# A change to a kernel

A Trainium2 kernel in raw Bass. Each change is traced through the code before it is run; then its result is given, and at the end why.

## The inputs

From the reference program:

~~~python
D_MODEL = 1024
BATCH = 1
SEQ = 1024
DEPTH = 1
DEC_BATCH = 8
DEC_SEQ = 8
PAST_LEN = 2048
PAGE_SIZE = 128
N_HEADS = 8
QK_NOPE = 64
QK_ROPE = 32
V_HEAD = 64
Q_LORA = 384
KV_LORA = 256
D_ATTN = N_HEADS * V_HEAD
D_CONV = D_MODEL // 2
CONV_WIDTH = 31
D_MIX = D_ATTN + D_CONV
D_IN = Q_LORA + KV_LORA + QK_ROPE + 2 * D_CONV
N_MEM = 256
X_HEADS = 4
X_HEAD_DIM = D_MODEL // X_HEADS
D_FF = 2816
FFN_CONV_WIDTH = 3
ROPE_THETA = 10000.0
EPS = 1e-6
Q_BLOCK = 128
NEG_INF = -1e30
ATTN_SCALE = (QK_NOPE + QK_ROPE) ** -0.5
X_SCALE = X_HEAD_DIM ** -0.5
kernel_name = 'hymba_mla_conformer_memxattn_convglu_step'
~~~

The reference program's inputs, by name, type and shape:

~~~text
x_prompt: float32 [1, 1024, 1024]
x_sample: float32 [8, 8, 1024]
cache_kv_latent: float32 [1, 160, 128, 256]
cache_k_rope: float32 [1, 160, 128, 32]
cache_mem_k: float32 [1, 8, 256, 4, 256]
cache_mem_v: float32 [1, 8, 256, 4, 256]
state_conv: float32 [1, 8, 30, 512]
state_ffn_conv: float32 [1, 8, 2, 2816]
page_table: int32 [8, 16]
mem_prompt: float32 [1, 256, 1024]
w_in: float32 [1, 1024, 1696]
g_q_a: float32 [1, 384]
w_q_b: float32 [1, 384, 768]
g_kv_a: float32 [1, 256]
w_uk: float32 [1, 256, 8, 64]
w_uv: float32 [1, 256, 8, 64]
w_dw: float32 [1, 31, 512]
b_dw: float32 [1, 512]
g_cln: float32 [1, 512]
b_cln: float32 [1, 512]
w_out: float32 [1, 1024, 1024]
g_mem: float32 [1, 1024]
w_xq: float32 [1, 1024, 1024]
w_xk: float32 [1, 1024, 1024]
w_xv: float32 [1, 1024, 1024]
w_xo: float32 [1, 1024, 1024]
w_up: float32 [1, 1024, 5632]
w_fdw: float32 [1, 3, 2816]
b_fdw: float32 [1, 2816]
w_down: float32 [1, 2816, 1024]
g_pre_mix: float32 [1, 1024]
g_post_mix: float32 [1, 1024]
g_pre_x: float32 [1, 1024]
g_post_x: float32 [1, 1024]
g_pre_ffn: float32 [1, 1024]
g_post_ffn: float32 [1, 1024]
~~~

## The kernel

This version passes the check below. Parts that the changes do not touch are left out, as marked.

~~~python
from contextlib import ExitStack
import concourse.bass as bass
from concourse import mybir
P = 128
F32 = mybir.dt.float32
F32R = mybir.dt.float32r
I32 = mybir.dt.int32
ALU = mybir.AluOpType
ACT = mybir.ActivationFunctionType
AX_X = mybir.AxisListType.X
D_MODEL, SEQ, DEC_B, DEC_S = 1024, 1024, 8, 8
PAST, PAGE = 2048, 128
HEADS, NOPE, ROPE, VH = 8, 64, 32, 64
Q_LORA, KV_LORA, D_CONV, CONV_W = 384, 256, 512, 31
XH, XD, N_MEM = 4, 256, 256
D_FF, FFN_W = 2816, 3
EPS = 1e-6
SAMPLE = DEC_B * DEC_S
T = SEQ + SAMPLE
KD = D_MODEL // P
KQ, KC, KU, KF = Q_LORA // P, KV_LORA // P, D_CONV // P, D_FF // P
PAGES = PAST // PAGE
PARTS = P // PAGES
PER_ROW = PAGE // PARTS
QT = SEQ // P
SCALE = float(NOPE + ROPE) ** -0.5
X_SCALE = float(XD) ** -0.5
CHUNKS = [(0, 512), (512, 512), (1024, SAMPLE)]
CPAD, FPAD = CONV_W - 1, FFN_W - 1
DOWN_F = 4
# ... lines 31 to 49 left out
    def sem(what):
        made.append(ctx.enter_context(nc.semaphore(f"{stage}_{what}")))
        return made[-1]
# ... lines 53 to 72 left out
def norm_stage(nc, K, name, src, n_k, width, gain, dst, dim, add_to=None, center=False, bias=None, func=None,
               store=None, split=None, prefetch=False):
    chunks = CHUNKS if width == T else [(0, width)]
    with ExitStack() as ctx:
# ... lines 77 to 81 left out
        sem = semaphores(nc, ctx, name)
        summed, mean_ready, centered = sem("summed"), sem("mean_ready"), sem("centered")
# ... lines 84 to 87 left out
        total = region(K.ps, 0)[:, 0:width]
# ... lines 89 to 200 left out
def accumulate(nc, K, out, slot, hi, lo, first=True, last=True, tiles=range(KD), chunks=CHUNKS):
# ... lines 202 to 208 left out
def linear_stage(nc, K, name, dst, n_f, halves, src=None, last=True):
    n = n_f // 2
    hi, lo = halves
    with ExitStack() as ctx:
        sem = semaphores(nc, ctx, name)
        copied = [sem(f"copied{s}") for s in range(2)]
# ... lines 215 to 267 left out
        sem = semaphores(nc, ctx, "glu")
# ... lines 269 to 315 left out
        sem = semaphores(nc, ctx, "rope")
# ... lines 317 to 350 left out
def value_stage(nc, K):
    with ExitStack() as ctx:
        sem = semaphores(nc, ctx, "value")
        wuv_full, summed, copied = (sem(w)
# ... lines 355 to 360 left out
        def _(pe):
            pe.wait_ge(wuv_full, 16)
            for t in range(QT):
                if t >= 4:
                    pe.wait_ge(copied, t - 3)
# ... lines 366 to 368 left out
                mm.then_inc(summed, 1)
        @block.scalar
        def _(act):
            for t in range(QT):
                act.wait_ge(summed, t + 1)
                nc.scalar.activation(K.v[:, t, :], K.ps[:, t % 4, :], ACT.Identity).then_inc(copied, 1)
def prompt_attention_stage(nc, K):
    with ExitStack() as ctx:
        def sb(what, shape):
            return ctx.enter_context(nc.sbuf_tensor(f"mla_{what}", shape, F32))
        sem = semaphores(nc, ctx, "mla")
# ... lines 380 to 386 left out
        prob = sb("prob", [P, 2, SEQ])
        prob_t = sb("prob_t", [P, 2, SEQ])
        top = sb("top", [P, QT])
        neg_top = sb("neg_top", [P, QT])
        den = sb("den", [P, QT])
        inv = sb("inv", [P, QT])
        w_full, proj_done, nope_ready, rope_parts, q_ready, ql_done, ql_copied = (
            sem(x) for x in ("w_full", "proj_done", "nope_ready", "rope_parts", "q_ready", "ql_done", "ql_copied"))
        scored, masked, top_found, top_ready, exped, turned, turned_copied, summed, inv_ready, normed = (
            sem(x) for x in ("scored", "masked", "top_found", "top_ready", "exped", "turned", "turned_copied",
# ... lines 397 to 400 left out
        turn = K.ps[:, 4:6, :].rearrange("p a b -> p (a b)")
        ql_acc = K.ps[:, 6, 0:KC * SAMPLE].rearrange("p (l t) -> p l t", l=KC)
        def score(i):
            return K.ps[:, 2 * (i % 2):2 * (i % 2) + 2, :].rearrange("p a b -> p (a b)")[:, 0:(i + 1) * P]
# ... lines 405 to 411 left out
        def _(pe):
            with pe.Fori(0, HEADS) as h:
                def scores(i):
                    if i >= 2:
                        pe.wait_ge(exped, h * QT + i - 1)
# ... lines 417 to 420 left out
                    mm.then_inc(scored, 1)
                pe.wait_ge(w_full, h * 16 + 16)
                pe.wait_ge(exped, h * QT)
# ... lines 424 to 435 left out
                pe.wait_ge(normed, h * QT)
# ... lines 437 to 443 left out
                for i in range(QT):
                    pe.wait_ge(exped, h * QT + i + 1)
# ... lines 446 to 450 left out
                    mm.then_inc(turned, 1)
# ... lines 452 to 454 left out
                    if i >= 2:
                        pe.wait_ge(normed, h * QT + i - 1)
# ... lines 457 to 459 left out
                    mm.then_inc(summed, 1)
        @block.scalar
        def _(act):
            with act.Fori(0, HEADS) as h:
                def exp(i):
                    act.wait_ge(top_ready, h * QT + i + 1)
                    nc.scalar.activation(prob[:, i % 2, 0:(i + 1) * P], score(i), ACT.Exp, bias=neg_top[:, i:i + 1],
                                         scale=SCALE, accum_out=den[:, i:i + 1]).then_inc(exped, 1)
                act.wait_ge(proj_done, h + 1)
                nc.scalar.activation(qh[0:NOPE, :], q_acc[0:NOPE, :], ACT.Identity).then_inc(nope_ready, 1)
                nc.scalar.activation(K.kh[0:NOPE, 0:SEQ], k_acc, ACT.Identity).then_inc(nope_ready, 1)
                exp(0)
                exp(1)
                for i in range(QT):
                    act.wait_ge(turned, h * QT + i + 1)
                    if i >= 2:
                        act.wait_ge(summed, h * QT + i - 1)
# ... lines 477 to 481 left out
        def _(dve):
            with dve.Fori(0, HEADS) as h:
                def find_top(i):
                    n = h * QT + i + 1
                    diag = score(i)[:, i * P:(i + 1) * P]
                    dve.wait_ge(scored, n)
                    nc.vector.tensor_tensor(diag, diag, K.causal[:, :], ALU.add).then_inc(masked, 1)
                    dve.wait_ge(masked, n)
                    nc.vector.tensor_reduce(top[:, i:i + 1], score(i), AX_X, ALU.max).then_inc(top_found, 1)
                    dve.wait_ge(top_found, n)
                    nc.vector.tensor_scalar(neg_top[:, i:i + 1], top[:, i:i + 1], -SCALE, None, ALU.mult
                                            ).then_inc(top_ready, 1)
                def conv_taps(first, last):
                    base = h * (2 * CONV_W)
                    out_p, out_s = K.cv_prompt[:, bass.ds(h, 1), :], K.cv_sample[:, bass.ds(h * 4, 4), :]
                    for w in range(first, last):
                        in_p = K.u_prompt[:, bass.ds(h, 1), w:w + 512]
                        in_s = K.u_sample[:, bass.ds(h * 4, 4), w:w + DEC_S]
                        scale = K.vecs[:, bass.ds(h * CONV_W + (VEC_AT["w_dw"] + w), 1)]
                        if w == 0:
                            bias = K.vecs[:, bass.ds(h + VEC_AT["b_dw"], 1)]
# ... lines 503 to 526 left out
                for l in range(KC):
                    ins = nc.vector.tensor_copy(
                        K.qlat[:, l, :, bass.ds(h, 1), :].rearrange("p b a s -> p b (a s)"),
                        ql_acc[:, l, :].rearrange("p (b s) -> p b s", b=DEC_B))
                ins.then_inc(ql_copied, 1)
                find_top(0)
                find_top(1)
                for i in range(QT):
                    if i + 2 < QT:
                        find_top(i + 2)
                    conv_taps(7 + 3 * i, 10 + 3 * i)
                    dve.wait_ge(exped, h * QT + i + 1)
                    nc.vector.reciprocal(inv[:, i:i + 1], den[:, i:i + 1]).then_inc(inv_ready, 1)
                    dve.wait_ge(inv_ready, h * QT + i + 1)
                    dve.wait_ge(summed, h * QT + i + 1)
                    nc.vector.tensor_scalar(K.attn[:, i, bass.ds(h * VH, VH)], K.ps[:, 6 + i % 2, 0:VH],
                                            inv[:, i:i + 1], None, ALU.mult).then_inc(normed, 1)
def turn_attention_stage(nc, K):
    with ExitStack() as ctx:
        sem = semaphores(nc, ctx, "turn")
        turned, copied = (sem(w) for w in ("turned", "copied"))
        block = ctx.enter_context(nc.Block())
        @block.tensor
        def _(pe):
            for t in range(QT):
                if t >= 4:
                    pe.wait_ge(copied, t - 3)
                for f in range(4):
                    mm = nc.tensor.transpose(K.ps[:, t % 4, f * P:(f + 1) * P], K.attn[:, t, f * P:(f + 1) * P],
                                             K.ident[:, :])
                mm.then_inc(turned, 1)
        @block.vector
        def _(dve):
            for t in range(QT):
                dve.wait_ge(turned, t + 1)
                nc.vector.tensor_copy(K.mix[:, 0:4, t * P:(t + 1) * P],
                                      K.ps[:, t % 4, :].rearrange("p (f q) -> p f q", f=4)).then_inc(copied, 1)
def paged_attention_stage(nc, K):
    with ExitStack() as ctx:
        def sb(what, shape, dt=F32):
# ... lines 567 to 619 stand in the diff
                if b >= 2:
                    pool.wait_ge(attended, b - 1)
                pool.indirect_dma_start(
                    out=past[b % 2][:, :], out_offset=None, in_=K.A.cache,
                    in_offset=bass.IndirectOffsetOnAxis(ap=K.page_rows[:, b:b + 1], axis=0)
                ).then_inc(gathered[b % 2], 16)
        @block.sync
        def _(sp):
# ... lines 628 to 813 stand in the diff
        summed, copied = (sem(w) for w in ("summed", "copied"))
        block = ctx.enter_context(nc.Block())
        @block.tensor
        def _(pe):
            for j in range(HEADS // 2):
                for par in range(2):
                    for l in range(KC):
                        mm = nc.tensor.matmul(K.ps[:, j, par * SAMPLE:(par + 1) * SAMPLE],
                                              K.wuv[:, l, j * P:(j + 1) * P], K.olat[:, l, 2 * j + par, :],
                                              start=l == 0, stop=l == KC - 1)
                mm.then_inc(summed, 1)
        @block.vector
        def _(dve):
            for j in range(HEADS // 2):
                dve.wait_ge(summed, j + 1)
                for par in range(2):
                    rows = slice(par * VH, (par + 1) * VH)
                    nc.vector.tensor_copy(K.mix[rows, j, SEQ:T], K.ps[rows, j, par * SAMPLE:(par + 1) * SAMPLE])
def memory_stage(nc, K, halves, mem_k, mem_v):
    with ExitStack() as ctx:
        sem = semaphores(nc, ctx, "mem")
        hi, lo = halves
        base, used = K.pair, K.unit_used
        copied = [sem(f"copied{s}") for s in range(2)]
        stored = sem("stored")
        block = ctx.enter_context(nc.Block())
        @block.sync
        def _(sp):
            load_units(sp, K, KD - 1)
            sp.wait_ge(copied[0], KD)
            sp.dma_start(K.A.mem_k_t, mem_k[:, :, :]).then_inc(stored, 16)
            sp.wait_ge(copied[1], KD)
            sp.dma_start(K.A.mem_v_t, mem_v[:, :, :]).then_inc(stored, 16)
# ... lines 847 to 851 left out
        def _(pe):
            with pe.Fori(0, KD) as f:
                pe.wait_ge(K.split_done[0], f + (base + 1))
                pe.wait_ge(copied[0], f)
# ... lines 856 to 858 left out
                pe.wait_ge(copied[1], f)
# ... lines 860 to 868 left out
        def _(act):
            with act.Fori(0, KD) as f:
                act.wait_ge(used[0], f + (base + 1))
                nc.scalar.activation(mem_k[:, bass.ds(f, 1), :], K.ps[:, 0, 0:N_MEM], ACT.Identity
                                     ).then_inc(copied[0], 1)
        @block.vector
        def _(dve):
            with dve.Fori(0, KD) as f:
                dve.wait_ge(used[1], f + (base + 1))
                nc.vector.tensor_copy(mem_v[:, :, bass.ds(f * P, P)], K.ps[:, 1:3, 0:P]).then_inc(copied[1], 1)
    K.pair += KD
    K.fed += KD - 1
def prompt_cross_stage(nc, K, halves, mem_k, mem_v, xo, xq_sample):
    with ExitStack() as ctx:
        def sb(what, shape):
            return ctx.enter_context(nc.sbuf_tensor(f"xp_{what}", shape, F32))
        sem = semaphores(nc, ctx, "xp")
# ... lines 886 to 888 left out
        prob = sb("prob", [P, 2, N_MEM])
        prob_t = sb("prob_t", [P, 2, 2, 512])
        top, neg_top, den, inv = (sb(x, [P, QT]) for x in ("top", "neg_top", "den", "inv"))
        hi, lo = halves
        base, used = K.pair, K.unit_used
        q_copied, kept, scored, top_found, top_ready, exped, inv_ready, normed, turned, turned_copied, summed, out = (
            sem(x) for x in ("q_copied", "kept", "scored", "top_found", "top_ready", "exped", "inv_ready", "normed",
                             "turned", "turned_copied", "summed", "out"))
        block = ctx.enter_context(nc.Block())
        def turn(g):
            return K.ps[:, 2 * g:2 * g + 2, :]
        fed = feed(nc, K, block, XH, True)
        @block.tensor
        def _(pe):
            with pe.Fori(0, XH) as h:
                def scores(i):
                    if i >= 2:
                        pe.wait_ge(exped, h * QT + i - 1)
# ... lines 907 to 910 left out
                    mm.then_inc(scored, 1)
                pe.wait_ge(turned_copied, h * 2)
                pe.wait_ge(out, h * 4)
                for s in range(2):
                    pe.wait_ge(K.split_done[s], h + (base + 1))
                    accumulate(nc, K, region(K.ps, s), s, lambda k, at, n: hi[:, k, at:at + n],
                               lambda k, at, n: lo[:, k, at:at + n]).then_inc(used[s], 1)
# ... lines 918 to 920 left out
                for i in range(QT):
                    g = i // G
                    pe.wait_ge(normed, h * QT + i + 1)
# ... lines 924 to 926 left out
                    mm.then_inc(turned, 1)
                    if i + 2 < QT:
                        scores(i + 2)
                    if i % G == G - 1:
                        pe.wait_ge(turned_copied, h * 2 + g + 1)
                        for f in range(2):
# ... lines 933 to 937 left out
                            mm.then_inc(summed, 1)
        @block.scalar
        def _(act):
            with act.Fori(0, XH) as h:
                def exp(i):
                    act.wait_ge(top_ready, h * QT + i + 1)
                    if i >= 2:
                        act.wait_ge(turned, h * QT + i - 1)
                    nc.scalar.activation(prob[:, i % 2, :], K.ps[:, 6 + i % 2, 0:N_MEM], ACT.Exp,
                                         bias=neg_top[:, i:i + 1], scale=X_SCALE, accum_out=den[:, i:i + 1]
                                         ).then_inc(exped, 1)
                act.wait_ge(used[0], h + (base + 1))
                nc.scalar.activation(q[:, 0, :], region(K.ps, 0), ACT.Identity).then_inc(q_copied, 1)
# ... lines 951 to 954 left out
                for i in range(QT):
                    if i % G == G - 1:
                        act.wait_ge(turned, h * QT + i + 1)
                        g = i // G
                        nc.scalar.activation(prob_t[:, g, :, :], turn(g), ACT.Identity).then_inc(turned_copied, 1)
# ... lines 960 to 962 left out
        def _(dve):
            with dve.Fori(0, XH) as h:
                def find_top(i):
                    n = h * QT + i + 1
                    dve.wait_ge(scored, n)
                    nc.vector.tensor_reduce(top[:, i:i + 1], K.ps[:, 6 + i % 2, 0:N_MEM], AX_X, ALU.max
                                            ).then_inc(top_found, 1)
                    dve.wait_ge(top_found, n)
                    nc.vector.tensor_scalar(neg_top[:, i:i + 1], top[:, i:i + 1], -X_SCALE, None, ALU.mult
                                            ).then_inc(top_ready, 1)
# ... lines 973 to 978 left out
                for i in range(QT):
                    dve.wait_ge(exped, h * QT + i + 1)
                    nc.vector.reciprocal(inv[:, i:i + 1], den[:, i:i + 1]).then_inc(inv_ready, 1)
                    dve.wait_ge(inv_ready, h * QT + i + 1)
                    nc.vector.tensor_scalar(prob[:, i % 2, :], prob[:, i % 2, :], inv[:, i:i + 1], None, ALU.mult
                                            ).then_inc(normed, 1)
                    if i + 2 < QT:
                        find_top(i + 2)
                    if i % G == G - 1:
                        g = i // G
                        for f in range(2):
                            dve.wait_ge(summed, h * 4 + 2 * g + f + 1)
# ... lines 991 to 994 left out
def sample_cross_stage(nc, K, xo, xq_sample):
    with ExitStack() as ctx:
        def sb(what, shape):
            return ctx.enter_context(nc.sbuf_tensor(f"xs_{what}", shape, F32))
        sem = semaphores(nc, ctx, "xs")
        R = XH * DEC_S
# ... lines 1001 to 1004 left out
        prob = sb("prob", [R, 2, N_MEM])
        prob_t = sb("prob_t", [P, 2, 2, R])
        stats = sb("stats", [R, 2, 4])
        loaded = [sem(f"loaded{s}") for s in range(2)]
        cleared, staged, scored, top_found, top_ready, exped, inv_ready, normed, turned, turned_copied, summed, out = (
            sem(x) for x in ("cleared", "staged", "scored", "top_found", "top_ready", "exped", "inv_ready", "normed",
# ... lines 1011 to 1052 left out
        def _(act):
            act.wait_ge(cleared, 1)
            with act.Fori(0, DEC_B // 2) as i:
                for s in range(2):
# ... lines 1057 to 1064 left out
                    nc.scalar.activation(prob[:, s, :], K.ps[0:R, 4 * s, 0:N_MEM], ACT.Exp, bias=stats[:, s, 1:2],
                                         scale=X_SCALE, accum_out=stats[:, s, 2:3]).then_inc(exped, 1)
# ... lines 1067 to 1091 left out
def ffn_stage(nc, K, halves, y):
    hi, lo = halves
    STEPS = KF // 2
    with ExitStack() as ctx:
        def sb(what, shape, dt=F32):
            return ctx.enter_context(nc.sbuf_tensor(f"ffn_{what}", shape, dt))
        sem = semaphores(nc, ctx, "ffn")
# ... lines 1099 to 1101 left out
        last = sb("last", [P, KF, 1 + DEC_B, FPAD])
# ... lines 1103 to 1125 left out
        def _(pe):
# ... lines 1127 to 1133 left out
            def down(f, j, outs):
                pe.wait_ge(hid_made, f)
                for t in range(KD):
# ... lines 1137 to 1142 left out
                    mm = accumulate(nc, K, acc[t % 2], t // DOWN_F, lambda k, at, n: hid_hi[:, k, at:at + n],
                                    lambda k, at, n: hid_lo[:, k, at:at + n],
                                    tiles=[2 * (t % DOWN_F), 2 * (t % DOWN_F) + 1])
# ... lines 1146 to 1155 left out
            for t in range(KD):
# ... lines 1157 to 1162 left out
                accumulate(nc, K, acc[t % 2], t // DOWN_F, lambda k, at, n: hid_hi[:, k, at:at + n],
                           lambda k, at, n: hid_lo[:, k, at:at + n],
                           tiles=[2 * (t % DOWN_F), 2 * (t % DOWN_F) + 1]).then_inc(down_done, 1)
# ... lines 1166 to 1199 left out
        def _(dve):
            def up(f, j):
                dve.wait_ge(g_copied, f * 3 + 3)
                nc.vector.tensor_copy(last[:, bass.ds(f, 1), 0, :].rearrange("p a w -> p (a w)"),
                                      g_prompt[:, SEQ:]).then_inc(kept, 1)
                nc.vector.tensor_copy(last[:, bass.ds(f, 1), 1:, :].rearrange("p a b w -> p (a b) w"),
                                      g_sample[:, :, DEC_S:]).then_inc(kept, 1)
                for w in range(FFN_W):
                    scale = K.vecs[:, bass.ds(f * FFN_W + (VEC_AT["w_fdw"] + w), 1)]
                    in_p, in_s = g_prompt[:, w:w + SEQ], g_sample[:, :, w:w + DEC_S]
                    if w == 0:
                        dve.wait_ge(multiplied, f)
                        bias = K.vecs[:, bass.ds(f + VEC_AT["b_fdw"], 1)]
                        nc.vector.tensor_scalar(conv[:, 0:SEQ], in_p, scale, bias, ALU.mult, ALU.add
                                                ).then_inc(tap_done, 1)
                        nc.vector.tensor_scalar(conv_s, in_s, scale, bias, ALU.mult, ALU.add).then_inc(tap_done, 1)
# ... lines 1216 to 1225 left out
                nc.vector.tensor_tensor(hid[:, :], acc[1], conv[:, :], ALU.mult).then_inc(multiplied, 1)
# ... lines 1227 to 1230 left out
            def add_down(outs):
                for t in range(KD):
                    dve.wait_ge(down_done, outs + t + 1)
                    nc.vector.tensor_tensor(y[:, t, :], acc[t % 2], y[:, t, :], ALU.add).then_inc(added, 1)
# ... lines 1235 to 1252 left out
def build(nc, A):
    K = Names()
    K.A = A
    with ExitStack() as top:
        def sb(stack, name, shape, dt=F32, side="left"):
            return stack.enter_context(nc.sbuf_tensor(name, shape, dt, side=side))
        K.ps = top.enter_context(nc.psum_tensor("ps", [P, 8, 512], F32))
        K.s_load = top.enter_context(nc.semaphore("s_load"))
        K.unit_in, K.hi_done, K.split_done, K.unit_used = (
            [top.enter_context(nc.semaphore(f"{x}{s}")) for s in range(2)]
            for x in ("unit_in", "hi_done", "split_done", "unit_used"))
        K.may_split, K.may_fetch = (top.enter_context(nc.semaphore(x)) for x in ("may_split", "may_fetch"))
        K.pair = K.fed = 0
        K.x = sb(top, "x", [P, KD, T])
        K.raw = sb(top, "raw", [P, 2, KD * P])
        K.w_hi, K.w_lo = (sb(top, n, [P, 2, KD * P], F32R) for n in ("w_hi", "w_lo"))
        K.vecs = sb(top, "vecs", [P, N_VEC])
        K.ident, K.ones, K.causal = (sb(top, n, [P, P]) for n in ("ident", "ones", "causal"))
        K.pages, K.part, K.page_rows = (sb(top, n, [P, DEC_B], I32) for n in ("pages", "part", "page_rows"))
        K.eps = sb(top, "eps", [P, 1])
# ... lines 1273 to 1276 left out
                K.qlat = sb(mixer, "qlat", [P, KC * DEC_B, HEADS * DEC_S], F32, "right")[:, :, :].rearrange(
                    "p (l b) (h s) -> p l b h s", l=KC, h=HEADS)
                K.qpe = sb(mixer, "qpe", [P, DEC_B, HEADS * DEC_S], F32, "right")[:, :, :].rearrange(
                    "p b (h s) -> p b h s", h=HEADS)
# ... lines 1281 to 1316 left out
                K.olat = sb(mixer, "olat", [P, KC, HEADS, SAMPLE], F32, "right")
# ... lines 1318 to 1356 left out
                return 1
            norm_stage(nc, K, "post_ffn", y, KD, T, "g_post_ffn", K.x, D_MODEL, add_to=K.x, store=store_y)
OUTS = {
    "y_t": [P, KD, T], "kv_latent_t": [P, KC, T], "k_rope_t": [ROPE, T],
    "conv_prompt_t": [KU, P, CPAD], "conv_sample_t": [KU, P, DEC_B, CPAD],
    "ffn_state_t": [P, KF, 1 + DEC_B, FPAD], "mem_k_t": [P, KD, N_MEM], "mem_v_t": [P, 2, D_MODEL],
}
def kernel(**inputs):
    import numpy as np
    import concourse.bacc as bacc
    from concourse.bass_utils import run_bass_kernel_spmd
    a = {k: np.asarray(v) for k, v in inputs.items()}
    w = {k: v[0] for k, v in a.items() if k[0:2] in ("w_", "g_", "b_")}
    def by_feature(rows):
        return rows.reshape(rows.shape[0], -1, P).transpose(2, 1, 0)
    def tiles(m):
        k, f = m.shape
        return m.reshape(k // P, P, f // P, P).transpose(2, 1, 0, 3).reshape(f // P, P, k)
    def columns(v):
        return v.reshape(-1, P, int(v.size // v.shape[0])).transpose(1, 0, 2).reshape(P, -1)
    d = {}
    d["x_t"] = by_feature(np.concatenate([a["x_prompt"][0], a["x_sample"].reshape(SAMPLE, D_MODEL)]))
    d["mem_t"] = by_feature(a["mem_prompt"][0])
    twice = np.repeat(np.arange(KU), 2)
    per_feature = dict(w, w_fdw=w["w_fdw"].T,
                       w_dw=w["w_dw"].T.reshape(KU, P, CONV_W)[twice].reshape(-1, CONV_W),
                       b_dw=w["b_dw"].reshape(KU, P)[twice].reshape(-1))
    d["vecs"] = np.concatenate([columns(per_feature[n]) for n, _ in VEC_SIZES], axis=1)
    pos = np.concatenate([np.arange(SEQ), PAST + np.tile(np.arange(DEC_S), DEC_B)]).astype(np.float32)
    half = ROPE // 2
    inv = (np.float32(10000.0) ** (-np.arange(half, dtype=np.float32) / np.float32(half))).astype(np.float32)
    ang = (pos[None, :] * inv[:, None]).astype(np.float32)
    cos, sin = np.cos(ang), np.sin(ang)
# ... lines 1390 to 1398 stand in the diff
    cuts = np.cumsum([Q_LORA, KV_LORA, ROPE, D_CONV])
    wq, wc, wpe, wa, wb = np.split(w["w_in"], cuts, axis=1)
    glu = np.concatenate([x for k in range(KU) for x in (wb[:, k * P:(k + 1) * P], wa[:, k * P:(k + 1) * P])], axis=1)
    units = [tiles(np.concatenate([wq, wc, wpe, wpe, wpe, swapped(wpe), glu], axis=1)), tiles(w["w_out"]),
             np.stack([tiles(w["w_xk"]), tiles(w["w_xv"])], axis=1).reshape(2 * KD, P, D_MODEL),
             tiles(w["w_xq"]), tiles(w["w_xo"])]
    heads = w["w_q_b"].reshape(KQ, P, HEADS, NOPE + ROPE)
    heads = np.concatenate([heads, swapped(heads[..., NOPE:])], axis=-1).transpose(2, 1, 0, 3).reshape(HEADS, P, -1)
    uk = w["w_uk"].reshape(KC, P, HEADS, NOPE).transpose(2, 1, 0, 3).reshape(HEADS, P, -1)
    uk_t = w["w_uk"].transpose(1, 2, 0)
    d["w_head_t"] = np.concatenate([heads, uk, np.concatenate([uk_t, uk_t], axis=1)], axis=2)
    d["w_uv_t"] = w["w_uv"].reshape(KC, P, HEADS * VH).transpose(1, 0, 2)
    value, gate = np.split(w["w_up"], 2, axis=1)
    up = np.stack([tiles(gate), tiles(value)], axis=1)
    down = w["w_down"].reshape(KF // 2, 2, P, KD // DOWN_F, DOWN_F, P).transpose(0, 3, 2, 4, 1, 5)
    down = down.reshape(KF // 2, KD // DOWN_F, P, D_MODEL)
    units += [up[0], up[1]]
    for i in range(1, KF // 2):
        units += [up[2 * i], down[i - 1], up[2 * i + 1]]
    d["units"] = np.concatenate(units + [down[-1]])
    d["cache"] = np.concatenate([a["cache_kv_latent"][0].reshape(-1, PER_ROW * KV_LORA),
                                 a["cache_k_rope"][0].reshape(-1, PER_ROW * ROPE)], axis=1)
    d["pages"] = np.repeat(a["page_table"].T, PARTS, axis=0)
    d["cache_k_t"] = a["cache_mem_k"][0].reshape(DEC_B, N_MEM, KD, P).transpose(0, 3, 2, 1)
    d["cache_v_t"] = a["cache_mem_v"][0].reshape(DEC_B, 2, P, D_MODEL).transpose(0, 2, 1, 3)
    d["state_conv_t"] = a["state_conv"][0].reshape(DEC_B, CPAD, KU, P).transpose(2, 3, 0, 1)
    d["state_ffn_t"] = a["state_ffn_conv"][0].reshape(DEC_B, FPAD, KF, P).transpose(3, 2, 0, 1)
    nc = bacc.Bacc("TRN2", target_bir_lowering=False, num_devices=1)
    A, arrays = Names(), {}
    for name, arr in d.items():
        arr = np.ascontiguousarray(arr)
        arrays[f"in_{name}"] = arr
        A.__dict__[name] = nc.dram_tensor(f"in_{name}", arr.shape, mybir.dt.from_np(arr.dtype),
# ... lines 1432 to 1450 left out
~~~

## The check

Each version is built for the chip and then run in the instruction-level simulator with its race detector on. The run must end, and the outputs must be finite and agree with the reference within bounds. A version can fail by a data race, a semaphore race, a deadlock, NaN or inf, wrong values, a read of memory that it has not written, or a refusal by the build. The simulator fills memory that was never written with NaN and refuses most reads of bytes that still belong to an earlier tile.

## Change 1, to the kernel above

~~~diff
--- before.py
+++ after.py
@@ -567,53 +567,54 @@
             return ctx.enter_context(nc.sbuf_tensor(f"paged_{what}", shape, dt))
         sem = semaphores(nc, ctx, "paged")
         R = HEADS * DEC_S
-        TILES = PER_ROW
-        PER_BANK = 512 // P
-        GROUPS = TILES * KC // PER_BANK
+        BANK = 512 // P
+        GROUPS = PER_ROW * KC // BANK
         ROPE_AT = PER_ROW * KV_LORA
+        ACT_GROUPS, DVE_GROUPS = [0, 1, 2, GROUPS - 1, GROUPS], list(range(3, GROUPS - 1))
         past = [sb(f"past{s}", [P, PER_ROW * (KV_LORA + ROPE)]) for s in range(2)]
-        q_rope = sb("q_rope", [P, DEC_B, PER_BANK * R])
-        rope_t = sb("rope_t", [P, PER_BANK * P])
-        lat_t = sb("lat_t", [P, 2, PER_BANK * P])
+        all_q_rope = sb("all_q_rope", [P, DEC_B, BANK * R])
+        q_rope = sb("q_rope", [P, BANK * R])
+        q_lat = sb("q_lat", [P, KC, R])
+        rope_t = sb("rope_t", [P, BANK * P])
+        lat_t = sb("lat_t", [P, KC, PAST])
         new_rope_t = sb("new_rope_t", [P, SAMPLE])
         new_rows = sb("new_rows", [SAMPLE, KV_LORA])
-        shifted = sb("shifted", [P, TILES + 1, R])
-        prob = sb("prob", [P, TILES + 1, R])
-        top = sb("top", [P, R])
-        mask = sb("mask", [SAMPLE, DEC_B * R])
-        tops = sb("tops", [P, R])
-        row_top = sb("row_top", [R, 1])
-        diag = sb("diag", [R, R])
-        part_sum = sb("part_sum", [P, R])
-        inv = sb("inv", [P, R])
+        mask = sb("mask", [R, DEC_B * SAMPLE])
+        prob = sb("prob", [R, PAST + SAMPLE])
+        prob_t = sb("prob_t", [P, PER_ROW * R])
+        prob_new = sb("prob_new", [SAMPLE, R])
+        o = sb("o", [R, KV_LORA])
+        tops, sums = sb("tops", [R, 3]), sb("sums", [R, 4])
         gathered = [sem(f"gathered{s}") for s in range(2)]
-        prepared, rows_turned, rows_copied = sem("prepared"), sem("rows_turned"), sem("rows_copied")
-        turned, act_copied, dve_copied = sem("turned"), sem("act_copied"), sem("dve_copied")
-        scored, new_scored = sem("scored"), sem("new_scored")
-        tile_top, new_masked, top_ready, top_turned = (
-            sem("tile_top"), sem("new_masked"), sem("top_ready"), sem("top_turned"))
-        top_found, diag_ready, top_spread, shift_done = (
-            sem("top_found"), sem("diag_ready"), sem("top_spread"), sem("shift_done"))
-        exped, part_summed, attended, summed, inv_ready, normed, may_go = (
-            sem("exped"), sem("part_summed"), sem("attended"), sem("summed"), sem("inv_ready"), sem("normed"),
-            sem("may_go"))
-        mask_in, tops_ready = sem("mask_in"), sem("tops_ready")
+        prepared, rows_turned, rows_copied, mask_in = (
+            sem(x) for x in ("prepared", "rows_turned", "rows_copied", "mask_in"))
+        turned, act_copied, dve_copied, staged, scored = (
+            sem(x) for x in ("turned", "act_copied", "dve_copied", "staged", "scored"))
+        new_masked, tops_found, top_ready, exped, summed, inv_ready = (
+            sem(x) for x in ("new_masked", "tops_found", "top_ready", "exped", "summed", "inv_ready"))
+        probs_turned, act_probs, dve_probs, attended, normed, o_turned, o_copied, may_go = (
+            sem(x) for x in ("probs_turned", "act_probs", "dve_probs", "attended", "normed", "o_turned", "o_copied",
+                             "may_go"))
         block = ctx.enter_context(nc.Block())
-        scores = [K.ps[:, 2 * s:2 * s + 2, :].rearrange("p a (t r) -> p (a t) r", r=R) for s in range(2)]
-        o = K.ps[:, 6, 0:KC * R].rearrange("p (l r) -> p l r", l=KC)
-        total = K.ps[:, 6, KC * R:(KC + 1) * R]
-        s_new = K.ps[0:SAMPLE, 7, 0:R]
-        spread = K.ps[:, 7, R:2 * R]
-        top_turn = K.ps[0:R, 7, 2 * R:2 * R + P]
-        def bank(s, q):
-            return K.ps[:, 4 + ((GROUPS + 1) * s + q) % 2, :]
-        ACT_GROUPS, DVE_GROUPS = GROUPS // 2 + 1, GROUPS // 2
-        def sequences(engine, step):
-            with engine.Fori(0, DEC_B // 2 - 1) as i:
+        scores = K.ps[0:R, 0:BANK, :].rearrange("p a b -> p (a b)")
+        prob_banks = [K.ps[:, 6, :], K.ps[:, 5, :]]
+        last = K.ps[:, 7, :]
+        o_acc, s_new = last[0:R, 0:KV_LORA], last[0:R, 256:256 + SAMPLE]
+        new_turn, o_turn = last[0:SAMPLE, 320:320 + R], last[:, 384:384 + KC * R]
+        half = PER_ROW // 2 * R
+        def bank(q):
+            return K.ps[:, 4 + q % 2, :]
+        def token(position):
+            own, j = divmod(position, BANK)
+            return j * BANK + own
+        def sequences(step):
+            def loop(engine):
+                with engine.Fori(0, DEC_B // 2 - 1) as i:
+                    for s in range(2):
+                        step(2 * i + s, s, True)
                 for s in range(2):
-                    step(2 * i + s, s, True)
-            for s in range(2):
-                step(DEC_B - 2 + s, s, s == 0)
+                    step(DEC_B - 2 + s, s, s == 0)
+            return loop
         @block.gpsimd
         def _(pool):
             for b in range(DEC_B):
@@ -628,186 +629,168 @@
             sp.dma_start(mask[:, :], K.A.new_mask).then_inc(mask_in, 16)
         @block.tensor
         def _(pe):
-            def turn(b, s, q, tiles):
-                if q == 0:
-                    pe.wait_ge(dve_copied, b * DVE_GROUPS)
-                elif q == 1:
-                    pe.wait_ge(act_copied, b * ACT_GROUPS)
-                elif q % 2 == 0:
-                    pe.wait_ge(act_copied, b * ACT_GROUPS + q // 2)
+            def copied(b, q):
+                if q in ACT_GROUPS:
+                    pe.wait_ge(act_copied, b * len(ACT_GROUPS) + (ACT_GROUPS.index(q) + 1))
                 else:
-                    pe.wait_ge(dve_copied, b * DVE_GROUPS + q // 2)
-                for j, at in enumerate(tiles):
-                    mm = nc.tensor.transpose(bank(s, q)[:, j * P:(j + 1) * P], past[s][:, at:at + P], K.ident[:, :])
-                mm.then_inc(turned, 1)
-            def turn_rope(b, s):
-                turn(b, s, 0, [ROPE_AT + j * P for j in range(PER_BANK)])
-            def turn_latents(b, s, g):
-                turn(b, s, g + 1, [(g * PER_BANK + j) * P for j in range(PER_BANK)])
-            def score_latents(b, s, g):
-                if g % 2 == 0:
-                    pe.wait_ge(dve_copied, b * DVE_GROUPS + g // 2 + 1)
-                else:
-                    pe.wait_ge(act_copied, b * ACT_GROUPS + g // 2 + 2)
-                for t in range(g * PER_BANK // KC, (g + 1) * PER_BANK // KC):
-                    j, own = divmod(t, PER_BANK)
-                    nc.tensor.matmul(scores[s][:, t, :], rope_t[:, j * P:(j + 1) * P],
-                                     q_rope[:, bass.ds(b, 1), own * R:(own + 1) * R].rearrange("p a r -> p (a r)"),
-                                     start=True, stop=False)
+                    pe.wait_ge(dve_copied, b * len(DVE_GROUPS) + (DVE_GROUPS.index(q) + 1))
+            def turn(b, s):
+                for q in range(GROUPS + 1):
+                    if q == 0:
+                        pe.wait_ge(act_copied, b * len(ACT_GROUPS))
+                        tiles = [ROPE_AT + j * P for j in range(BANK)]
+                    else:
+                        if q >= 2:
+                            copied(b, q - 2)
+                        tiles = [(token(t) * KC + l) * P for l in range(KC) for t in (2 * q - 2, 2 * q - 1)]
+                    for j, at in enumerate(tiles):
+                        mm = nc.tensor.transpose(bank(q)[:, j * P:(j + 1) * P], past[s][:, at:at + P], K.ident[:, :])
+                    mm.then_inc(turned, 1)
+            def score(b, between=None):
+                copied(b, GROUPS)
+                copied(b, GROUPS - 2)
+                pe.wait_ge(staged, 2 * b + 2)
+                for c in range(BANK):
+                    at = slice(c * 512, (c + 1) * 512)
+                    nc.tensor.matmul(scores[:, at], q_rope[:, c * R:(c + 1) * R], rope_t[:, :], start=True, stop=False)
                     for l in range(KC):
-                        at = (t * KC + l) % PER_BANK * P
-                        mm = nc.tensor.matmul(scores[s][:, t, :], lat_t[:, g % 2, at:at + P],
-                                              K.qlat[:, l, bass.ds(b, 1), :, :].rearrange("p a h s -> p (a h s)"),
-                                              start=False, stop=l == KC - 1)
+                        nc.tensor.matmul(scores[:, at], q_lat[:, l, :], lat_t[:, l, at], start=False, stop=l == KC - 1)
+                    if c == 1 and between is not None:
+                        between()
+                nc.tensor.matmul(s_new, q_rope[:, 2 * R:3 * R], new_rope_t[:, :], start=True, stop=False)
+                for l in range(KC):
+                    mm = nc.tensor.matmul(s_new, q_lat[:, l, :], K.c[:, l, SEQ:T], start=False, stop=l == KC - 1)
                 mm.then_inc(scored, 1)
-            def turn_top(b):
-                pe.wait_ge(top_ready, b + 1)
+            def attend(b, s):
+                pe.wait_ge(exped, 2 * b + 2)
                 pe.sem_inc(may_go, 1)
-                nc.tensor.transpose(top_turn, top[:, :], K.ident[:, :]).then_inc(top_turned, 1)
-            def spread_top(b):
-                pe.wait_ge(diag_ready, b + 1)
-                nc.tensor.matmul(spread, K.ones[0:R, :], diag[:, :], start=True, stop=True).then_inc(top_spread, 1)
-            def score_new(b):
-                pe.wait_ge(shift_done, b)
+                for h in range(2):
+                    for j in range(PER_ROW // 2):
+                        t = h * (PER_ROW // 2) + j
+                        mm = nc.tensor.transpose(prob_banks[h][:, j * R:(j + 1) * R], prob[:, t * P:(t + 1) * P],
+                                                 K.ident[0:R, 0:R])
+                    if h == 0:
+                        mm.then_inc(probs_turned, 1)
+                nc.tensor.transpose(new_turn, prob[:, PAST:], K.ident[0:R, 0:R]).then_inc(probs_turned, 1)
+                pe.wait_ge(act_probs, b + 1)
+                for t in range(PER_ROW):
+                    if t == PER_ROW // 2:
+                        pe.wait_ge(dve_probs, b + 1)
+                    at = token(t) * KV_LORA
+                    nc.tensor.matmul(o_acc, prob_t[:, t * R:(t + 1) * R], past[s][:, at:at + KV_LORA], start=t == 0,
+                                     stop=False)
+                nc.tensor.matmul(o_acc, prob_new[:, :], new_rows[:, :], start=False, stop=True).then_inc(attended, 1)
+            def turn_out(b):
+                pe.wait_ge(normed, b + 1)
                 pe.sem_inc(may_go, 1)
                 for l in range(KC):
-                    nc.tensor.matmul(s_new, K.c[:, l, SEQ:T],
-                                     K.qlat[:, l, bass.ds(b, 1), :, :].rearrange("p a h s -> p (a h s)"),
-                                     start=l == 0, stop=False)
-                nc.tensor.matmul(s_new, new_rope_t[:, :], q_rope[:, bass.ds(b, 1), 2 * R:3 * R].rearrange(
-                    "p a r -> p (a r)"), start=False, stop=True).then_inc(new_scored, 1)
-            def attend(b, s):
-                pe.wait_ge(exped, b + 1)
-                pe.wait_ge(normed, b * KC)
-                for l in range(KC):
-                    for t in range(TILES):
-                        at = t * KV_LORA + l * P
-                        nc.tensor.matmul(o[:, l, :], past[s][:, at:at + P], prob[:, t, :], start=t == 0, stop=False)
-                    mm = nc.tensor.matmul(o[:, l, :], new_rows[:, l * P:(l + 1) * P], prob[0:SAMPLE, TILES, :],
-                                          start=False, stop=True)
-                mm.then_inc(attended, 1)
-                pe.wait_ge(part_summed, b + 1)
-                nc.tensor.matmul(total, K.ones[:, :], part_sum[:, :], start=True, stop=True).then_inc(summed, 1)
-            def prepare(b, s, before=None):
-                turn_rope(b, s)
-                turn_latents(b, s, 0)
-                if before is not None:
-                    turn_top(before)
-                turn_latents(b, s, 1)
-                if before is not None:
-                    pe.wait_ge(shift_done, before)
-                score_latents(b, s, 0)
-                turn_latents(b, s, 2)
-                if before is not None:
-                    spread_top(before)
-                score_latents(b, s, 1)
-                for g in range(3, GROUPS):
-                    turn_latents(b, s, g)
-                    score_latents(b, s, g - 1)
-                score_latents(b, s, GROUPS - 1)
-                score_new(b)
+                    mm = nc.tensor.transpose(o_turn[:, l * R:(l + 1) * R], o[:, l * P:(l + 1) * P],
+                                             K.ident[0:R, 0:R])
+                mm.then_inc(o_turned, 1)
             pe.wait_ge(prepared, 5)
             for l in range(KC):
-                mm = nc.tensor.transpose(K.ps[0:SAMPLE, 7, l * P:(l + 1) * P], K.c[:, l, SEQ:T], K.ident[:, :])
+                mm = nc.tensor.transpose(last[0:SAMPLE, l * P:(l + 1) * P], K.c[:, l, SEQ:T], K.ident[:, :])
             mm.then_inc(rows_turned, 1)
             pe.wait_ge(gathered[0], 16)
+            turn(0, 0)
             pe.wait_ge(rows_copied, 1)
-            prepare(0, 0)
+            score(0)
             def step(b, s, more):
                 if more:
                     pe.wait_ge(gathered[1 - s], 8 * (b + s) + 16)
-                    prepare(b + 1, 1 - s, b)
+                    pe.wait_ge(dve_probs, b)
+                    turn(b + 1, 1 - s)
+                attend(b, s)
+                if more:
+                    score(b + 1, lambda: turn_out(b))
                 else:
-                    turn_top(b)
-                    spread_top(b)
-                attend(b, s)
-            sequences(pe, step)
+                    turn_out(b)
+            sequences(step)(pe)
         @block.scalar
         def _(act):
-            def copies(b, s, groups):
+            def copies(b, groups):
                 for q in groups:
-                    act.wait_ge(turned, b * (GROUPS + 1) + q + 1)
+                    act.wait_ge(turned, b * (GROUPS + 1) + (q + 1))
                     if q == 0:
-                        act.wait_ge(scored, b * GROUPS)
-                        nc.scalar.activation(rope_t[:, :], bank(s, q), ACT.Identity).then_inc(act_copied, 1)
-                        continue
-                    act.wait_ge(scored, b * GROUPS + max(q - 2, 0))
-                    nc.scalar.activation(lat_t[:, (q - 1) % 2, :], bank(s, q), ACT.Identity).then_inc(act_copied, 1)
-            copies(0, 0, range(0, GROUPS + 1, 2))
+                        nc.scalar.activation(rope_t[:, :], bank(q), ACT.Identity).then_inc(act_copied, 1)
+                    else:
+                        nc.scalar.activation(lat_t[:, :, (2 * q - 2) * P:2 * q * P],
+                                             bank(q).rearrange("p (l c) -> p l c", l=KC), ACT.Identity
+                                             ).then_inc(act_copied, 1)
+            def stage(b):
+                act.wait_ge(scored, b)
+                nc.scalar.activation(q_lat[:, :, :], K.qlat[:, :, bass.ds(b, 1), :, :].rearrange(
+                    "p l a h s -> p l (a h s)"), ACT.Identity).then_inc(staged, 1)
+                nc.scalar.activation(q_rope[:, :], all_q_rope[:, bass.ds(b, 1), :].rearrange("p a r -> p (a r)"),
+                                     ACT.Identity).then_inc(staged, 1)
+            act.wait_ge(prepared, 5)
+            stage(0)
+            copies(0, ACT_GROUPS)
             def step(b, s, more):
                 if more:
-                    copies(b + 1, 1 - s, range(0, GROUPS - 2, 2))
-                act.wait_ge(shift_done, b + 1)
+                    stage(b + 1)
+                    copies(b + 1, ACT_GROUPS[0:3])
+                act.wait_ge(top_ready, b + 1)
+                act.wait_ge(probs_turned, 2 * b)
+                nc.scalar.activation(prob[:, 0:PAST], scores, ACT.Exp, bias=tops[:, 2:3], scale=SCALE,
+                                     accum_out=sums[:, 0:1]).then_inc(exped, 1)
+                nc.scalar.activation(prob[:, PAST:], s_new, ACT.Exp, bias=tops[:, 2:3], scale=SCALE,
+                                     accum_out=sums[:, 1:2]).then_inc(exped, 1)
+                if more:
+                    copies(b + 1, ACT_GROUPS[3:])
+                act.wait_ge(probs_turned, 2 * b + 1)
                 act.wait_ge(attended, b)
-                act.wait_ge(part_summed, b)
-                nc.scalar.activation(prob[:, :, :], shifted[:, :, :], ACT.Exp, scale=SCALE).then_inc(exped, 1)
-                if more:
-                    copies(b + 1, 1 - s, range(GROUPS - 2, GROUPS + 1, 2))
-            sequences(act, step)
+                nc.scalar.activation(prob_t[:, 0:half], prob_banks[0], ACT.Identity).then_inc(act_probs, 1)
+            sequences(step)(act)
         @block.vector
         def _(dve):
-            def copies(b, s, groups):
-                for q in groups:
-                    dve.wait_ge(turned, b * (GROUPS + 1) + q + 1)
-                    dve.wait_ge(scored, b * GROUPS + max(q - 2, 0))
-                    nc.vector.tensor_copy(lat_t[:, (q - 1) % 2, :], bank(s, q)).then_inc(dve_copied, 1)
-            nc.vector.memset(q_rope[:, :, :], 0.0).then_inc(prepared, 1)
-            nc.vector.memset(shifted[64:128, TILES, :], -1e30).then_inc(prepared, 1)
+            def copies(b):
+                dve.wait_ge(scored, b)
+                for q in DVE_GROUPS:
+                    dve.wait_ge(turned, b * (GROUPS + 1) + (q + 1))
+                    nc.vector.tensor_copy(lat_t[:, :, (2 * q - 2) * P:2 * q * P],
+                                          bank(q).rearrange("p (l c) -> p l c", l=KC)).then_inc(dve_copied, 1)
+            nc.vector.memset(all_q_rope[:, :, :], 0.0).then_inc(prepared, 1)
             nc.vector.memset(new_rope_t[:, :], 0.0).then_inc(prepared, 1)
-            dve.wait_ge(prepared, 3)
+            dve.wait_ge(prepared, 2)
+            for own in range(BANK):
+                ins = nc.vector.tensor_copy(all_q_rope[own * ROPE:(own + 1) * ROPE, :, own * R:(own + 1) * R],
+                                            K.qpe[64:96, :, :, :].rearrange("p b h s -> p b (h s)"))
+            ins.then_inc(prepared, 2)
             nc.vector.tensor_copy(new_rope_t[64:96, :], K.kh[64:96, SEQ:T]).then_inc(prepared, 1)
-            for j in range(PER_BANK):
-                ins = nc.vector.tensor_copy(q_rope[j * ROPE:(j + 1) * ROPE, :, j * R:(j + 1) * R],
-                                            K.qpe[64:96, :, :, :].rearrange("p b h s -> p b (h s)"))
-            ins.then_inc(prepared, 1)
             dve.wait_ge(rows_turned, 1)
-            nc.vector.tensor_copy(new_rows[:, :], K.ps[0:SAMPLE, 7, 0:KV_LORA]).then_inc(rows_copied, 1)
-            copies(0, 0, range(1, GROUPS + 1, 2))
+            nc.vector.tensor_copy(new_rows[:, :], last[0:SAMPLE, 0:KV_LORA]).then_inc(rows_copied, 1)
+            copies(0)
             dve.wait_ge(mask_in, 16)
-            def norm(b):
-                dve.wait_ge(summed, b + 1)
-                nc.vector.reciprocal(inv[:, :], total).then_inc(inv_ready, 1)
-                dve.wait_ge(inv_ready, b + 1)
-                for l in range(KC):
-                    nc.vector.tensor_tensor(
-                        K.olat[:, l, :, bass.ds(b * DEC_S, DEC_S)], o[:, l, :].rearrange("p (h s) -> p h s", h=HEADS),
-                        inv[:, :].rearrange("p (h s) -> p h s", h=HEADS), ALU.mult).then_inc(normed, 1)
-            def step(b, s, more, first=False):
-                dve.wait_ge(scored, b * GROUPS + GROUPS)
-                nc.vector.tensor_reduce(top[:, :], scores[s].rearrange("p t r -> p r t"), AX_X, ALU.max
-                                        ).then_inc(tile_top, 1)
-                dve.wait_ge(new_scored, b + 1)
-                dve.wait_ge(exped, b)
-                nc.vector.tensor_tensor(shifted[0:SAMPLE, TILES, :], s_new, mask[:, bass.ds(b * R, R)], ALU.add
+            def step(b, s, more):
+                dve.wait_ge(scored, b + 1)
+                nc.vector.tensor_tensor(s_new, s_new, mask[:, bass.ds(b * SAMPLE, SAMPLE)], ALU.add
                                         ).then_inc(new_masked, 1)
-                dve.wait_ge(tile_top, b + 1)
+                nc.vector.tensor_reduce(tops[:, 0:1], scores, AX_X, ALU.max).then_inc(tops_found, 1)
                 dve.wait_ge(new_masked, b + 1)
-                nc.vector.tensor_tensor(top[0:SAMPLE, :], top[0:SAMPLE, :], shifted[0:SAMPLE, TILES, :], ALU.max
+                nc.vector.tensor_reduce(tops[:, 1:2], s_new, AX_X, ALU.max).then_inc(tops_found, 1)
+                dve.wait_ge(tops_found, 2 * b + 2)
+                nc.vector.tensor_scalar(tops[:, 2:3], tops[:, 0:1], tops[:, 1:2], -SCALE, ALU.max, ALU.mult
                                         ).then_inc(top_ready, 1)
                 if more:
-                    copies(b + 1, 1 - s, [1])
-                dve.wait_ge(top_turned, b + 1)
-                nc.vector.tensor_reduce(row_top[:, :], top_turn, AX_X, ALU.max).then_inc(top_found, 1)
-                dve.wait_ge(top_found, b + 1)
-                nc.vector.tensor_scalar(diag[:, :], K.ident[0:R, 0:R], row_top[:, 0:1], None, ALU.mult
-                                        ).then_inc(diag_ready, 1)
-                if more:
-                    copies(b + 1, 1 - s, [3])
-                dve.wait_ge(top_spread, b + 1)
-                nc.vector.tensor_copy(tops[:, :], spread).then_inc(tops_ready, 1)
-                dve.wait_ge(tops_ready, b + 1)
-                nc.vector.tensor_tensor(shifted[:, 0:TILES, :], scores[s], tops[:, :].unsqueeze(1).broadcast_to(
-                    [P, TILES, R]), ALU.subtract)
-                nc.vector.tensor_tensor(shifted[0:SAMPLE, TILES, :], shifted[0:SAMPLE, TILES, :], tops[0:SAMPLE, :],
-                                        ALU.subtract).then_inc(shift_done, 1)
-                if more:
-                    copies(b + 1, 1 - s, range(5, GROUPS + 1, 2))
-                dve.wait_ge(exped, b + 1)
-                dve.wait_ge(summed, b)
-                nc.vector.tensor_reduce(part_sum[:, :], prob[:, :, :].rearrange("p t r -> p r t"), AX_X, ALU.add
-                                        ).then_inc(part_summed, 1)
-                norm(b)
-            sequences(dve, step)
+                    copies(b + 1)
+                dve.wait_ge(exped, 2 * b + 2)
+                nc.vector.tensor_tensor(sums[:, 2:3], sums[:, 0:1], sums[:, 1:2], ALU.add).then_inc(summed, 1)
+                dve.wait_ge(summed, b + 1)
+                nc.vector.reciprocal(sums[:, 3:4], sums[:, 2:3]).then_inc(inv_ready, 1)
+                dve.wait_ge(probs_turned, 2 * b + 2)
+                dve.wait_ge(attended, b)
+                nc.vector.tensor_copy(prob_new[:, :], new_turn)
+                nc.vector.tensor_copy(prob_t[:, half:], prob_banks[1]).then_inc(dve_probs, 1)
+                dve.wait_ge(inv_ready, b + 1)
+                dve.wait_ge(attended, b + 1)
+                nc.vector.tensor_scalar(o[:, :], o_acc, sums[:, 3:4], None, ALU.mult).then_inc(normed, 1)
+                dve.wait_ge(o_turned, b + 1)
+                for l in range(KC):
+                    nc.vector.tensor_copy(K.olat[:, l, :, bass.ds(b * DEC_S, DEC_S)],
+                                          o_turn[:, l * R:(l + 1) * R].rearrange("p (h s) -> p h s", h=HEADS)
+                                          ).then_inc(o_copied, 1)
+            sequences(step)(dve)
 def sample_value_stage(nc, K):
     with ExitStack() as ctx:
         sem = semaphores(nc, ctx, "sv")
@@ -1390,9 +1373,9 @@
     d["rope"] = np.concatenate([cos, cos, -sin, sin]).astype(np.float32)
     d["ident"] = np.eye(P, dtype=np.float32)
     d["causal"] = np.triu(np.full((P, P), -1e30, np.float32), 1)
-    same = np.eye(DEC_B, dtype=bool)[:, None, :, None] & np.triu(np.ones((DEC_S, DEC_S), bool))[None, :, None, :]
+    same = np.eye(DEC_B, dtype=bool)[None, :, :, None] & np.tril(np.ones((DEC_S, DEC_S), bool))[:, None, None, :]
     mask = np.where(same, 0.0, -1e30).astype(np.float32)
-    d["new_mask"] = np.repeat(mask[:, :, :, None, :], HEADS, axis=3).reshape(SAMPLE, -1)
+    d["new_mask"] = np.tile(mask.reshape(DEC_S, -1), (HEADS, 1))
     d["part"] = np.tile((np.arange(P, dtype=np.int32) % PARTS)[:, None], (1, DEC_B))
     def swapped(cols):
         return np.concatenate([cols[..., half:], cols[..., :half]], axis=-1)
~~~

### Trace

1. The hunks, in order.
- Buffers: `TILES` and `PER_BANK` give way to `PER_ROW` and `BANK`, and `ACT_GROUPS` and `DVE_GROUPS` become lists. `q_rope` splits into `all_q_rope` and a staged `q_rope`. `q_lat`, a larger `lat_t`, row-form `prob`, `prob_t`, `prob_new`, `o` and `sums` are new. Semaphores are renamed.
- PSUM: scores take banks 0-3, `bank(q)` banks 4-5, `prob_banks` banks 6 and 5, and `last` bank 7.
- PE: `turn`, `score`, `attend` and `turn_out` replace the old preparation code.
- ACT: `stage`, copies of groups 0, 1, 2, 7, 8, two exponentials, and the copy of the first half of the probabilities.
- DVE: copies of groups 3-6, mask and tops, sums, second half of the probabilities, norm, output copies.
- Host: the `new_mask` layout is transposed.

2. Constants. PAGES = 2048/128 = 16, PARTS = 128/16 = 8, PER_ROW = 128/8 = 16, KC = 2, BANK = 4, R = 64. GROUPS = 16*2/4 = 8, so `ACT_GROUPS` = [0,1,2,7,8] and `DVE_GROUPS` = [3,4,5,6]. All nine groups are covered once.

3. Is each `prepared` wait met by the right work? The two memsets give 2, and `dve.wait_ge(prepared, 2)` follows them. The last of four copies adds 2 and the rope copy adds 1, so 5 is reached only when everything has finished. `then_inc(prepared, 2)` is an unusual amount. The Trainium skill's overview states that compute semaphores step by 1, without stating whether a build refuses 2, so a small doubt stays.

4. Host mask. `same` has shape (8, 8, 8, 1) & (8, 1, 1, 8), giving (query s, b, b', key). Reshaping to (8, 512) and tiling 8 times gives row h*8+s and column b*64 + b'*8 + key. `mask[:, bass.ds(b * SAMPLE, SAMPLE)]` picks exactly this, and `tril` allows key <= query. The shape [64, 512] matches the tile. Closed.

5. Token order. `token(position)` with position = own*4+j returns j*4+own. Rope column block j holds tokens 4j..4j+3 in four 32-row groups. `scores` chunk c uses `q_rope[:, c*R:(c+1)*R]`, the own = c rows, against `rope_t`, so column c*512+j*128 is token 4j+c = token(4c+j). Latent positions 2q-2 and 2q-1 use the same `token`, and `attend` uses `token(t) * KV_LORA`. For q = 1, `tiles` orders l outermost, which fits `"p (l c) -> p l c"`. Closed.

6. Does `turn` reuse banks 4 and 5 safely within one sequence? For b = 0: q=0 waits `act_copied` 0; q=2 waits 1; q=3 waits 2; q=4 waits 3; q=5..8 wait `dve_copied` 1, 2, 3, 4. Each waits on group q-2, the last user of its bank. For the next sequence, q=0 waits `act_copied` 5, which covers groups 7 and 8. The step's `pe.wait_ge(dve_probs, b)` covers the previous probabilities in bank 5. Closed within `turn`.

7. Is bank 5 free when `attend(b)` writes it? The PE order in `step(0, 0, True)` is `turn(1, 1)`, then `attend(0, 0)`, then `score(1, ...)`. The last transposes of `turn(1, 1)` are group 7 into `bank(7)` = bank 4 + 7%2 = 5, and group 8 into bank 4. Group 8's wait is `copied(1, 6)`, `dve_copied` >= 8, which says nothing of group 7.

The ACT order in the same step is `stage(1)`, `copies(1, [0,1,2])`, the two exponentials bringing `exped` to 2, and only then `copies(1, ACT_GROUPS[3:])`, groups 7 and 8. The read of bank 5 by group 7 thus stands behind both exponentials.

`attend(0, 0)` opens with `pe.wait_ge(exped, 2 * b + 2)`, which is 2. It writes eight transposes into `prob_banks[0]`, bank 6, then eight into `prob_banks[1] = K.ps[:, 5, :]`. No wait stands between the halves; only `probs_turned` is incremented. The first PE wait on `act_copied` beyond group 2 of sequence 1 is `copied(b, GROUPS)` in `score(1)`, after all of `attend(0)`.

8. Could another edge order them? A write after the group 7 read would need `act_copied` 9, or something ACT signals later. `act_probs` is later on ACT, but PE waits for it only after the h = 1 transposes. In the other direction, ACT's group 7 copy waits only `turned` >= 17, from `turn(1, 1)`, and not `probs_turned`. So the PE write of 512 columns on rows 0-127 of bank 5 and the ACT read of those bytes are unordered both ways. Both become eligible once `exped` reaches 2. If the transposes win, `lat_t` columns 1536-1791 hold probabilities instead of latents. This follows to a data race in the first trip.

9. A middle trip, b = 3: PE waits `exped` 8, and group 7 of sequence 4 is still uncopied behind it on ACT. The same conflict recurs for every b with `more`. In the last step, b = 7, no `turn` precedes, so bank 5 is clear there.

10. Bank 7 inside `attend(0)`. `new_turn` is in `last[0:64, 320:384]` and DVE reads it in `nc.vector.tensor_copy(prob_new[:, :], new_turn)` after `probs_turned` 2. PE waits only `act_probs` 1 before matmuls into `o_acc`, `last[0:64, 0:256]`. The wait on `dve_probs` comes at t = 8. The bytes differ but bank and quadrants are the same. The Trainium skill's PSUM page says a PE write with a VectorE read on one bank and quadrant collides even at disjoint columns. This is a second possible conflict.

11. Bank 7 after `turn_out(0)`: DVE copies `o_turn` after `o_turned`, while PE runs chunks 2 and 3 and then writes `s_new` into bank 7. No PE wait on `o_copied` is printed. That is a further unordered bank pair.

12. Deadlock? ACT's exponential of b needs `top_ready` b+1; DVE gives it from `scored` b+1 before `copies(b + 1)`. PE's `turn(b+1)` needs those copies, and `attend(b)` needs the exponential. `stage(b+1)` needs only `scored` b+1. `turn_out(b)` needs `normed`, which needs `attended` b+1, already issued. No cycle is found.

13. Staging. `stage(b)` overwrites `q_lat` after `scored` b, and PE's `score(b)` waits `staged` 2b+2. `rope_t` for b+1 is rewritten after `stage(b+1)` has seen `scored` b+1. DVE's `lat_t` copies wait the same. Closed.

14. Space. Small buffers grow by roughly 17 KiB, chiefly `lat_t` at 16384 bytes against 4096, and `prob` at 8448 against 4352. Surrounding allocations are left out, so the total cannot be formed.

15. Weighing. The bank 5 overlap is on identical bytes, has no ordering edge either way, and is reached in the first step. The bank 7 pairs come later and touch disjoint columns. Wrong values would only follow from the race. Build refusal over space or the increment of 2 has no printed support. The forecast is a data race on bank 5 between the `attend` transposes and ACT's copy of group 7.

Verdict before the run: it fails with a data race (chance of passing: 4 in 100).

### Result

The version failed with a data race.

~~~text
PsumBankConflict: PSUM bank conflict (core 0): PE WRITE(ps) and the earlier Activation READ(ps) both use PSUM bank 5, partitions 0-31, and nothing orders them: the earlier instruction is Activation instruction #211 and engine PE is only synchronized with Activation instructions through #210.
Prior Instruction I-3236 : ACT Activation wait:S[paged_turned]>=R[Activation_tmp_3233] out=[dt.float32@paged_lat_t_set+1536:[[4096, 128], [2048, 2], [1, 256]]] in=[dt.float32@ps_set+2560:[[4096, 128], [1, 512]], 0, 1, 0] func=ActivationFunctionType.Identity  update:S[paged_act_copied]++1
Current Instruction I-2831 :  PE Matmult out=[dt.float32@ps_set+2560:[[4096, 128], [1, 64]]] in=[dt.float32@ident_set:[[128, 64], [1, 64]], dt.float32@paged_prob_set+1024:[[2112, 64], [1, 128]]] start_tensor_calc=True stop_tensor_calc=True is_transpose=True tile_size=(64, 128) tile_position=(0, 0) 
~~~

## Trying a fix

Steps 7 and 8 found this fault. The earlier ACT read of `ps_set+2560` is group 7 of the next sequence leaving bank 5 for `lat_t`, and the PE transpose there is the h = 1 half of `attend`. Steps 10 and 11 name two bank 7 pairs of the same kind, mended too.

~~~diff
--- before.py
+++ after.py
@@ -658,12 +658,15 @@
                     if c == 1 and between is not None:
                         between()
+                pe.wait_ge(o_copied, KC * b)
                 nc.tensor.matmul(s_new, q_rope[:, 2 * R:3 * R], new_rope_t[:, :], start=True, stop=False)
                 for l in range(KC):
                     mm = nc.tensor.matmul(s_new, q_lat[:, l, :], K.c[:, l, SEQ:T], start=False, stop=l == KC - 1)
                 mm.then_inc(scored, 1)
-            def attend(b, s):
+            def attend(b, s, more):
                 pe.wait_ge(exped, 2 * b + 2)
                 pe.sem_inc(may_go, 1)
                 for h in range(2):
+                    if h == 1 and more:
+                        copied(b + 1, GROUPS - 1)
                     for j in range(PER_ROW // 2):
                         t = h * (PER_ROW // 2) + j
@@ -674,7 +677,6 @@
                 nc.tensor.transpose(new_turn, prob[:, PAST:], K.ident[0:R, 0:R]).then_inc(probs_turned, 1)
                 pe.wait_ge(act_probs, b + 1)
+                pe.wait_ge(dve_probs, b + 1)
                 for t in range(PER_ROW):
-                    if t == PER_ROW // 2:
-                        pe.wait_ge(dve_probs, b + 1)
                     at = token(t) * KV_LORA
                     nc.tensor.matmul(o_acc, prob_t[:, t * R:(t + 1) * R], past[s][:, at:at + KV_LORA], start=t == 0,
@@ -701,5 +703,5 @@
                     pe.wait_ge(dve_probs, b)
                     turn(b + 1, 1 - s)
-                attend(b, s)
+                attend(b, s, more)
                 if more:
                     score(b + 1, lambda: turn_out(b))
~~~

In the first step PE now waits for `act_copied` 9 before writing bank 5, and ACT reaches group 7 needing only transposes already issued. `dve_probs` 1 frees bank 7 of the `new_turn` read, and `o_copied` 2 frees it of the `o_turn` reads before `s_new`. DVE reaches both counts without the work PE holds back, so no deadlock is seen. No buffer or semaphore is added. A fault resting on left-out lines remains the main risk. Chance of passing: 87 in 100.

The patched version passed the check.

The run confirms that the patched version passes; it was not run on a chip. It does not prove the `dve_probs` and `o_copied` hunks, since no run tested them alone. The patch cures the reported fault. "before writing bank 5" is too wide: `turn(1, 1)` writes it earlier, and the wait guards the h = 1 transposes. The first eight `o_acc` matmuls lose their overlap with DVE's `prob_t` copy; a count on the `prob_new` copy would keep it.

## Why change 1 failed

The deciding rule, in the message, is that two engines using one bank on the same partitions need an order. Before the change banks 4 and 5 held only turned groups, and `turn` waited for the copy of the bank's last group. The Trainium skill's PSUM page says an overlapping PE write and ScalarE read of one bank and quadrant raises `PSUM_COLLISION` and mostly corrupts the read. A chip would be exposed to that, and to overwritten latents if PE wins.

The trace in hindsight. The forecast was right. Steps 7 and 8 decided it, and their counts hold. Step 4 is false in "`same` has shape (8, 8, 8, 1)": `np.eye(DEC_B, dtype=bool)[None, :, :, None]` is (1, 8, 8, 1), though the result still broadcasts to (8, 8, 8, 8). Step 14 gave no total because surrounding allocations are left out; its growth, 17,688 bytes, recounts. The run reached the simulator, so that space and the increment of 2 in step 3 were accepted by the build. The bank 7 pairs in steps 10 and 11 were not reported. The patched version orders both, so no run shows whether the check would have refused them.

To carry over. When a change gives one PSUM bank two roles across pipelined steps, find the reader's last access in its engine's own program order, and check that the next writer waits, directly or through a chain of waits, on a count signalled by a compute instruction or a drain of that engine at or after that access, not before it.
